# Unit 14's expert gather split into two bounds-checked passes over the lower and upper halves of the expert table

A Trainium2 kernel in raw Bass, reviewed for correctness before it was run.

## The reference

~~~python
import math
import jax
import jax.numpy as jnp
from jax import lax
import numpy as np
D_MODEL = 1024
BATCH = 1
SEQ = 256
DEPTH = 1
HEAD_DIM = 64
DIL_GROUPS = ((128, 1), (512, 4), (2048, 16))
N_DIL_GROUPS = 3
DIL_HEADS = 4
MOBA_HEADS = 8
MOBA_BLOCK = 256
MOBA_TOPK = 3
MOBA_Q_CHUNK = 16
N_SELF_HEADS = N_DIL_GROUPS * DIL_HEADS + MOBA_HEADS
REL_BUCKETS = 32
REL_MAX_DIST = 2048
N_MEM = 256
CROSS_HEADS = 4
CROSS_HEAD_DIM = 128
PEER_HEADS = 8
PEER_N_KEYS = 128
PEER_N_EXPERTS = PEER_N_KEYS * PEER_N_KEYS
PEER_KEY_DIM = 256
PEER_TOPK = 16
PEER_TOKEN_CHUNK = 128
RMS_EPS = 1e-6
NEG_INF = -1e30
DIL_WIDTH = N_DIL_GROUPS * 3 * DIL_HEADS * HEAD_DIM
MOBA_WIDTH = 3 * MOBA_HEADS * HEAD_DIM
GATE_WIDTH = 2 * D_MODEL
IN_COLS = DIL_WIDTH + MOBA_WIDTH + GATE_WIDTH
kernel_name = 'hybrid_dilated_moba_peer_layer'
def rmsnorm(x, g):
    xf = x.astype(jnp.float32)
    y = xf * lax.rsqrt(jnp.mean(xf * xf, axis=-1, keepdims=True) + RMS_EPS)
    return (y * g.astype(jnp.float32)).astype(x.dtype)
def t5_bucket(n):
    max_exact = REL_BUCKETS // 2
    nf = jnp.maximum(n, 1).astype(jnp.float32)
    large = max_exact + (jnp.log(nf / max_exact) / math.log(REL_MAX_DIST / max_exact)
                         * (REL_BUCKETS - max_exact)).astype(jnp.int32)
    large = jnp.minimum(large, REL_BUCKETS - 1)
    return jnp.where(n < max_exact, n, large)
def dilated_group(q, k, v, window, dilation, bias_tab):
    B, S, H, hd = q.shape
    d = dilation
    blk = window // d
    L = S // d
    nb = -(-L // blk)
    Lp = nb * blk
    def to_sub(t):
        return t.reshape(B, L, d, H, hd).transpose(0, 2, 3, 1, 4)
    qs = jnp.pad(to_sub(q), ((0, 0), (0, 0), (0, 0), (0, Lp - L), (0, 0))).reshape(B, d, H, nb, blk, hd)
    def windows(t):
        tp = jnp.pad(to_sub(t), ((0, 0), (0, 0), (0, 0), (blk, Lp - L), (0, 0))).reshape(B, d, H, nb + 1, blk, hd)
        return jnp.concatenate([tp[:, :, :, :-1], tp[:, :, :, 1:]], axis=-2)
    kw = windows(k)
    vw = windows(v)
    logits = jnp.einsum('bdhnqc,bdhnkc->bdhnqk', qs, kw).astype(jnp.float32) * (hd ** -0.5)
    rel = (blk + jnp.arange(blk))[:, None] - jnp.arange(2 * blk)[None, :]
    in_window = (rel >= 0) & (rel <= blk)
    key_sub = (jnp.arange(nb)[:, None] - 1) * blk + jnp.arange(2 * blk)[None, :]
    mask = in_window[None] & (key_sub >= 0)[:, None, :]
    bias = bias_tab[t5_bucket(jnp.clip(rel, 0) * d)].transpose(2, 0, 1).astype(jnp.float32)
    logits = jnp.where(mask, logits + bias[:, None], NEG_INF)
    lse = jax.nn.logsumexp(logits, axis=-1)
    p = jnp.exp(logits - lse[..., None])
    out = jnp.einsum('bdhnqk,bdhnkc->bdhnqc', p, vw.astype(jnp.float32))
    out = out.reshape(B, d, H, Lp, hd)[:, :, :, :L].transpose(0, 3, 1, 2, 4).reshape(B, S, H, hd)
    lse = lse.reshape(B, d, H, Lp)[:, :, :, :L].transpose(0, 3, 1, 2).reshape(B, S, H)
    return out, lse
def moba(q, k, v, bias_tab):
    B, S, H, hd = q.shape
    blk = MOBA_BLOCK
    nblk = -(-S // blk)
    Sp = nblk * blk
    scale = hd ** -0.5
    def prep(t):
        return jnp.pad(t, ((0, 0), (0, Sp - S), (0, 0), (0, 0))).transpose(0, 2, 1, 3)
    qt, kt, vt = prep(q), prep(k), prep(v)
    qb = qt.reshape(B, H, nblk, blk, hd)
    kb = kt.reshape(B, H, nblk, blk, hd)
    vb = vt.reshape(B, H, nblk, blk, hd)
    table_t = bias_tab.T.astype(jnp.float32)
    rel = jnp.arange(blk)[:, None] - jnp.arange(blk)[None, :]
    own_bias = bias_tab[t5_bucket(jnp.clip(rel, 0))].transpose(2, 0, 1).astype(jnp.float32)
    lo = jnp.einsum('bhnqc,bhnkc->bhnqk', qb, kb).astype(jnp.float32) * scale
    lo = jnp.where(rel >= 0, lo + own_bias[:, None], NEG_INF)
    m_own = jnp.max(lo, axis=-1)
    p_own = jnp.exp(lo - m_own[..., None])
    s_own = jnp.sum(p_own, axis=-1).reshape(B, H, Sp)
    acc_own = jnp.einsum('bhnqk,bhnkc->bhnqc', p_own, vb.astype(jnp.float32)).reshape(B, H, Sp, hd)
    m_own = m_own.reshape(B, H, Sp)
    kmean = jnp.mean(kb.astype(jnp.float32), axis=-2)
    gs = jnp.einsum('bhsc,bhnc->bhsn', qt.astype(jnp.float32), kmean)
    q_blk = jnp.arange(Sp) // blk
    gs = jnp.where(jnp.arange(nblk)[None, :] < q_blk[:, None], gs, NEG_INF)
    topk = min(MOBA_TOPK, nblk)
    _, sel = lax.top_k(gs, topk)
    sel_ok = jnp.arange(topk)[None, :] < q_blk[:, None]
    qc_n = MOBA_Q_CHUNK
    nc = Sp // qc_n
    xs = (qt.reshape(B, H, nc, qc_n, hd).transpose(2, 0, 1, 3, 4),
          sel.reshape(B, H, nc, qc_n, topk).transpose(2, 0, 1, 3, 4),
          sel_ok.reshape(nc, qc_n, topk),
          jnp.arange(Sp).reshape(nc, qc_n))
    b_i = jnp.arange(B)[:, None, None, None]
    h_i = jnp.arange(H)[None, :, None, None]
    def past_blocks(args):
        qc, ic, okc, pos = args
        kg = kb[b_i, h_i, ic]
        vg = vb[b_i, h_i, ic]
        lg = jnp.einsum('bhqc,bhqnjc->bhqnj', qc, kg).astype(jnp.float32) * scale
        dist = pos[None, None, :, None, None] - (ic[..., None] * blk + jnp.arange(blk))
        lg = jnp.where(okc[None, None, :, :, None], lg + table_t[h_i[..., None], t5_bucket(dist)], NEG_INF)
        lg = lg.reshape(B, H, qc_n, topk * blk)
        m = jnp.max(lg, axis=-1)
        p = jnp.exp(lg - m[..., None])
        s = jnp.sum(p, axis=-1)
        acc = jnp.einsum('bhqk,bhqkc->bhqc', p, vg.reshape(B, H, qc_n, topk * blk, hd).astype(jnp.float32))
        return acc, s, m
    acc_p, s_p, m_p = lax.map(past_blocks, xs)
    acc_p = acc_p.transpose(1, 2, 0, 3, 4).reshape(B, H, Sp, hd)
    s_p = s_p.transpose(1, 2, 0, 3).reshape(B, H, Sp)
    m_p = m_p.transpose(1, 2, 0, 3).reshape(B, H, Sp)
    m = jnp.maximum(m_own, m_p)
    a_o = jnp.exp(m_own - m)
    a_p = jnp.exp(m_p - m)
    out = (acc_own * a_o[..., None] + acc_p * a_p[..., None]) / (s_own * a_o + s_p * a_p)[..., None]
    return out[:, :, :S].transpose(0, 2, 1, 3).reshape(B, S, H * hd)
def cross_attention(h, m, w_q, w_kv, w_o):
    B, S, _ = h.shape
    M = m.shape[1]
    q = (h @ w_q).reshape(B, S, CROSS_HEADS, CROSS_HEAD_DIM)
    kv = (m @ w_kv).reshape(B, M, 2, CROSS_HEADS, CROSS_HEAD_DIM)
    lg = jnp.einsum('bshc,bmhc->bhsm', q, kv[:, :, 0]).astype(jnp.float32) * (CROSS_HEAD_DIM ** -0.5)
    p = jax.nn.softmax(lg, axis=-1)
    o = jnp.einsum('bhsm,bmhc->bshc', p, kv[:, :, 1].astype(jnp.float32)).reshape(B, S, CROSS_HEADS * CROSS_HEAD_DIM)
    return o.astype(h.dtype) @ w_o
def peer(h, w_q, sub_keys, u, v):
    B, S, D = h.shape
    T = B * S
    hf = h.reshape(T, D)
    q = (hf @ w_q).reshape(T, PEER_HEADS, 2, PEER_KEY_DIM // 2)
    sc = jnp.einsum('thpc,pkc->thpk', q, sub_keys).astype(jnp.float32)
    v1, i1 = lax.top_k(sc, PEER_TOPK)
    cand = (v1[:, :, 0, :, None] + v1[:, :, 1, None, :]).reshape(T, PEER_HEADS, PEER_TOPK * PEER_TOPK)
    cidx = (i1[:, :, 0, :, None] * PEER_N_KEYS + i1[:, :, 1, None, :]).reshape(T, PEER_HEADS, PEER_TOPK * PEER_TOPK)
    top, pos = lax.top_k(cand, PEER_TOPK)
    experts = jnp.take_along_axis(cidx, pos, axis=-1).reshape(T, PEER_HEADS * PEER_TOPK)
    gates = jax.nn.softmax(top, axis=-1).reshape(T, PEER_HEADS * PEER_TOPK)
    C = PEER_TOKEN_CHUNK
    nc = T // C
    def token_block(args):
        xc, ec, gc = args
        a = jax.nn.gelu(jnp.einsum('cd,ced->ce', xc, u[ec]).astype(jnp.float32), approximate=False)
        return jnp.einsum('ce,ced->cd', gc * a, v[ec].astype(jnp.float32))
    y = lax.map(token_block, (hf.reshape(nc, C, D), experts.reshape(nc, C, -1), gates.reshape(nc, C, -1)))
    return y.reshape(B, S, D).astype(h.dtype)
def setup_inputs(seed: int = 0) -> dict:
    key = jax.random.key(seed)
    ks = jax.random.split(key, 20)
    f32 = jnp.float32
    D = D_MODEL
    def nrm(k, shape, scale):
        return jax.random.normal(k, shape, f32) * scale
    def gain(k, shape):
        return 1.0 + 0.05 * jax.random.normal(k, shape, f32)
    wa = DIL_HEADS * HEAD_DIM
    wb = MOBA_HEADS * HEAD_DIM
    wc = CROSS_HEADS * CROSS_HEAD_DIM
    return {
        'x': nrm(ks[0], (BATCH, SEQ, D), 1.0),
        'mem': nrm(ks[1], (BATCH, N_MEM, D), 1.0),
        'rel_bias': nrm(ks[2], (REL_BUCKETS, N_SELF_HEADS), 0.5),
        'g_mix': gain(ks[3], (DEPTH, D)),
        'w_in': nrm(ks[4], (DEPTH, D, IN_COLS), D ** -0.5),
        'b_gate': nrm(ks[5], (DEPTH, GATE_WIDTH), 0.02),
        'w_branch_a': nrm(ks[6], (DEPTH, wa, D), wa ** -0.5),
        'w_branch_b': nrm(ks[7], (DEPTH, wb, D), wb ** -0.5),
        'w_out': nrm(ks[8], (DEPTH, D, D), D ** -0.5),
        'g_cross': gain(ks[9], (DEPTH, D)),
        'g_mem': gain(ks[10], (DEPTH, D)),
        'w_q_cross': nrm(ks[11], (DEPTH, D, wc), D ** -0.5),
        'w_kv_cross': nrm(ks[12], (DEPTH, D, 2 * wc), D ** -0.5),
        'w_o_cross': nrm(ks[13], (DEPTH, wc, D), wc ** -0.5),
        'g_ffn': gain(ks[14], (DEPTH, D)),
        'w_q_peer': nrm(ks[15], (DEPTH, D, PEER_HEADS * PEER_KEY_DIM), D ** -0.5),
        'peer_sub_keys': nrm(ks[16], (DEPTH, 2, PEER_N_KEYS, PEER_KEY_DIM // 2), (PEER_KEY_DIM // 2) ** -0.5),
        'peer_u': nrm(ks[17], (DEPTH, PEER_N_EXPERTS, D), D ** -0.5),
        'peer_v': nrm(ks[18], (DEPTH, PEER_N_EXPERTS, D), 0.5),
        'g_final': gain(ks[19], (D,)),
    }
def reference(x, mem, rel_bias, g_mix, w_in, b_gate, w_branch_a, w_branch_b, w_out,
              g_cross, g_mem, w_q_cross, w_kv_cross, w_o_cross,
              g_ffn, w_q_peer, peer_sub_keys, peer_u, peer_v, g_final):
    B, S, D = x.shape
    for l in range(DEPTH):
        h = rmsnorm(x, g_mix[l])
        proj = h @ w_in[l]
        p_dil = proj[..., :DIL_WIDTH].reshape(B, S, N_DIL_GROUPS, 3, DIL_HEADS, HEAD_DIM)
        p_moba = proj[..., DIL_WIDTH:DIL_WIDTH + MOBA_WIDTH].reshape(B, S, 3, MOBA_HEADS, HEAD_DIM)
        p_gate = proj[..., DIL_WIDTH + MOBA_WIDTH:] + b_gate[l]
        outs = []
        lses = []
        for gi, (win, dil) in enumerate(DIL_GROUPS):
            o, s = dilated_group(p_dil[:, :, gi, 0], p_dil[:, :, gi, 1], p_dil[:, :, gi, 2], win, dil,
                                 rel_bias[:, gi * DIL_HEADS:(gi + 1) * DIL_HEADS])
            outs.append(o)
            lses.append(s)
        wgt = jax.nn.softmax(jnp.stack(lses, axis=0), axis=0)
        o_dil = jnp.sum(wgt[..., None] * jnp.stack(outs, axis=0), axis=0).reshape(B, S, DIL_HEADS * HEAD_DIM).astype(x.dtype)
        o_moba = moba(p_moba[:, :, 0], p_moba[:, :, 1], p_moba[:, :, 2],
                      rel_bias[:, N_DIL_GROUPS * DIL_HEADS:]).astype(x.dtype)
        gates = jax.nn.sigmoid(p_gate.astype(jnp.float32)).astype(x.dtype).reshape(B, S, 2, D)
        merged = gates[:, :, 0] * (o_dil @ w_branch_a[l]) + gates[:, :, 1] * (o_moba @ w_branch_b[l])
        x = x + merged @ w_out[l]
        x = x + cross_attention(rmsnorm(x, g_cross[l]), rmsnorm(mem, g_mem[l]),
                                w_q_cross[l], w_kv_cross[l], w_o_cross[l])
        x = x + peer(rmsnorm(x, g_ffn[l]), w_q_peer[l], peer_sub_keys[l], peer_u[l], peer_v[l])
    return rmsnorm(x, g_final)
_drawn_inputs = setup_inputs
def setup_inputs(seed=0):
    import zlib
    import numpy as np
    out = dict(_drawn_inputs(seed))
    spreads = {}
    factors = {'b_gate': 5.849, 'g_cross': 2.932}
    for name, (base, spread) in spreads.items():
        noise = np.random.default_rng([zlib.crc32(name.encode()), seed]).standard_normal(out[name].shape)
        drawn = base * np.exp(spread * noise) if base else spread * noise
        out[name] = jnp.asarray(drawn.astype(out[name].dtype))
    for name, factor in factors.items():
        out[name] = (out[name] * factor).astype(out[name].dtype)
    return out
~~~

## The kernel before

This version passed the check below.

Parts that the change does not touch are left out, as marked.

~~~python
from contextlib import ExitStack
import numpy as np
import concourse.bass as bass
from concourse import mybir
ALU = mybir.AluOpType
ACT = mybir.ActivationFunctionType
AX = mybir.AxisListType
F32 = mybir.dt.float32
F32R = mybir.dt.float32r
U32 = mybir.dt.uint32
P = 128
D = 1024
S = 256
TILES = S // P
CHUNKS = D // P
HEAD_DIM = 64
DIL_HEADS, DIL_GROUPS = 4, 3
MOBA_HEADS = 8
SELF_HEADS = DIL_HEADS * DIL_GROUPS + MOBA_HEADS
SOFTMAXES = DIL_HEADS + MOBA_HEADS
CROSS_HEADS, CROSS_DIM = 4, 128
PEER_HEADS, PEER_KEYS, TOPK = 8, 128, 16
EPS = 1e-6
MASKED = -1e30
LINE = 383
LINE_PAD = 384
LINE_COPIES = 16
LINE_AFTER = "qkv4"
BIAS_BEHIND = [f"qkv{5 + a}" for a in range(P // LINE_COPIES)]
MEM_AFTER = "qkv3"
MEM_NORM_AT = 4
PAIR_ROWS = [(0, 1, 16), (1, 1, 8), (2, 1, 5), (3, 1, 4), (4, 1, 3), (5, 3, 2), (8, 8, 1)]
PAIRS = sum(n * w for _, n, w in PAIR_ROWS)
BEST_ROWS = [(0, 1, 0, 8), (1, 1, 0, 4), (2, 2, 0, 2), (4, 4, 0, 1)]
OTHER_ROWS = [(0, 1, 8, 8), (1, 1, 4, 4), (2, 1, 2, 3), (3, 1, 2, 2), (4, 1, 1, 2), (5, 3, 1, 1), (8, 8, 0, 1)]
BEST_PAIRS = sum(n * w for _, n, _, w in BEST_ROWS)
PANEL = 2048
GATE_ORDER = [0, 1, 2, 5, 6, 7, 3, 4]
PANELS = ([f"qkv{j}" for j in range(15)] + [f"gate{j}" for j in GATE_ORDER]
          + ["branch_a", "branch_b0", "branch_b1", "kv0", "kv1"] + [f"out{j}" for j in range(4)] + ["kv2", "kv3"]
          + [f"qcross{j}" for j in range(2)] + [f"ocross{j}" for j in range(2)]
          + [f"qpeer{j}" for j in range(PEER_HEADS)])
RAW_RING = 2
SPLIT_RING = 3
RING = 8
GROUP = 2
DIAGS = 4
UNITS = TILES * PEER_HEADS
SLOTS = UNITS * TOPK
BUFFERS = 16
SINGLES_FROM = 8
HALVED = 2
OWN_PLACE_OVER = 2
AHEAD = 2
SOFTMAX_AFTER = 6
QUERIES_FIRST = 3
GATES_AT_SLOT = 5
def over_slots(unit, first, last):
    n = last - first + 1
    return {first + i: [(unit, k) for k in range(16 * i // n, 16 * (i + 1) // n)] for i in range(n)}
ROUTE_AT = {}
for part_of_route in (over_slots(1, 0, 10), over_slots(2, 11, 21), over_slots(3, 26, 37), over_slots(4, 38, 50),
                      over_slots(5, 51, 65), over_slots(6, 66, 79)):
    ROUTE_AT.update(part_of_route)
GATES_AT = {13: 1, 25: 2, 42: 3, 56: 4, 70: 5}
SPLIT_LO_AT = {15: 3, 27: 4, 39: 5, 52: 6, 66: 7}
SPLIT_HI_BEHIND = {4: 3, 11: 4, 17: 5, 23: 6, 30: 7}
QUERY_BEHIND = {8: 3, 14: 4, 20: 5, 27: 6, 34: 7}
SOFTMAX_BEHIND = {3: 2, 8: 3, 17: 4, 23: 5, 31: 6, 38: 7}
LAST_SPLIT = PANELS.index("qpeer2")
OWN_PLACE = SPLIT_RING
QUERY_UNITS = PEER_HEADS - QUERIES_FIRST
ALL_FROM = QUERY_UNITS * TOPK
BANKS = 4
IN_Y = ("turn_mem0", "turn_cross0")
WARMING = 8
LOW_CUT = 1024
OVER_ARENA = {"qpeer0": 16384, "qpeer2": 18432, "qkv2": 12800}
LOADED_EARLY = {"qkv2": None, "qpeer0": None, "qpeer2": None, "qpeer5": 6, "qpeer6": 7, "qpeer7": 1}
EARLY_BEHIND = {"out1": "qpeer0", "kv0": "qpeer5", "kv1": "qpeer6", "kv2": "qpeer2", "qpeer4": "qpeer7"}
RAW_LOADED = [name for name in PANELS if name not in LOADED_EARLY]
FIRST_BUFFERS = [0, 5, 8, 2, 3, 4, 9, 10, 11, 12, 13]
JOINS = {52: 6, 68: 7, ALL_FROM + 5: 1, ALL_FROM + 6: 14, ALL_FROM + 7: 15}
def ring_order():
    waiting, user = list(FIRST_BUFFERS), {}
    buffers, before = [], []
    for n in range(ALL_FROM + TOPK):
        b = JOINS[n] if n in JOINS else waiting.pop(0)
        waiting.append(b)
        buffers.append(b)
        before.append(user.get(b))
        user[b] = n
    return buffers, before
BUFFER_OF_SLOT, SLOT_BEFORE = ring_order()
PLACE_OF = {"ocross1": OWN_PLACE, "qpeer0": PANELS.index("qcross0") % SPLIT_RING,
            "qpeer1": PANELS.index("qcross1") % SPLIT_RING}
LAST_PLACE = PANELS.index("ocross0") % SPLIT_RING
PANEL_BEFORE = {"qpeer0": "qcross0", "qpeer1": "qcross1", "qpeer2": "ocross0"}
def split_place(n):
    if PANELS[n] in PLACE_OF:
        return PLACE_OF[PANELS[n]]
    return n % SPLIT_RING if n < LAST_SPLIT else LAST_PLACE
def place_free_behind(n):
    name = PANELS[n]
    if name == "ocross1":
        return "turn_cross3"
    before = PANEL_BEFORE.get(name, PANELS[n - SPLIT_RING if n < LAST_SPLIT else n - 1])
    return last_product_of_panel(before)
def self_softmax_heads(r):
    if r < DIL_HEADS:
# ... lines 111 to 116 left out
GATE_AFTER_SCORES = {0: 0, 1: 1, 3: 2, 5: 5, 7: 6, 9: 7, 11: 3}
GATE_AFTER_TURN = {5: 4}
IN_QUERIES = (0, 1)
# ... lines 120 to 197 left out
PRODUCTS = product_order()
PLACE = {name: n for n, (name, _) in enumerate(PRODUCTS)}
TAKER = {name: "dve" if e == "both" else e for name, e in PRODUCTS}
# ... lines 201 to 208 left out
def build(nc, x_in, mem_in, rel_bias, panels, keys_in, experts, gain_cols, gain_rows, ident_in,
          onehot_in, mask_in, iota_in, out):
    with ExitStack() as ctx:
        def sb(name, shape, dt=F32):
            return ctx.enter_context(nc.sbuf_tensor(name, shape, dt))
        def sem(name):
            return ctx.enter_context(nc.semaphore(name))
        line_dram = nc.dram_tensor("line_scratch", [LINE_COPIES, SELF_HEADS, LINE_PAD], F32)
        x = sb("x", [P, TILES, D])
        raw = sb("raw", [P, RAW_RING, PANEL])
        with (nc.sbuf_tensor("w_hi", [P, SPLIT_RING, PANEL], F32R) as w_hi,
              nc.sbuf_tensor("w_lo", [P, SPLIT_RING, PANEL], F32R) as w_lo,
              nc.sbuf_tensor("o_hi", [P, CHUNKS, S], F32R) as o_hi,
              nc.sbuf_tensor("o_lo", [P, CHUNKS, S], F32R) as o_lo):
# ... lines 223 to 229 left out
        iota = sb("iota", [P, PAIRS])
        keysT = sb("keysT", [P, 2, PEER_KEYS])
        qpT = sb("qpT", [P, 2, 2, S])
        work = sb("work", [P, TOPK * PAIRS])
        neg_max = sb("neg_max", [P, SOFTMAXES, TILES])
        row_max = sb("row_max", [P, SOFTMAXES, TILES])
        row_sum = sb("row_sum", [P, SOFTMAXES, TILES])
        row_inv = sb("row_inv", [P, SOFTMAXES, TILES])
        c_neg = sb("c_neg", [P, CROSS_HEADS, TILES])
        c_sum = sb("c_sum", [P, CROSS_HEADS, TILES])
        c_inv = sb("c_inv", [P, CROSS_HEADS, TILES])
        sumsq = sb("sumsq", [P, 5, TILES])
        meansq = sb("meansq", [P, 5, TILES])
        root = sb("root", [P, 5, TILES])
        rstd = sb("rstd", [P, 5, TILES])
        spare = sb("spare", [P, 1])
        half_sq = sb("half_sq", [P, 3])
        ffn_sq = sb("ffn_sq", [P, 2 * TILES])
        key_cur = sb("key_cur", [P, 2, PEER_KEYS])
        key_rest = sb("key_rest", [P, 2, PEER_KEYS])
        ranked = sb("ranked", [P, 2, 2, TOPK])
        ranked_i = sb("ranked_i", [P, 2, TOPK], U32)
        pairs = sb("pairs", [P, 2, PAIRS])
        pairs_rest = sb("pairs_rest", [P, PAIRS])
        top = sb("top", [P, TOPK])
        top_at = sb("top_at", [P, TOPK], U32)
        top_atf = sb("top_atf", [P, TOPK])
        expert_f = sb("expert_f", [P, TOPK])
        expert = sb("expert", [P, AHEAD, TOPK], U32)
        neg_top = sb("neg_top", [P, 1])
        top_exp = sb("top_exp", [P, TOPK])
        top_sum = sb("top_sum", [P, 1])
        top_inv = sb("top_inv", [P, 1])
        gate = sb("gate", [P, AHEAD, TOPK])
        dots = sb("dots", [P, TOPK])
        acts = sb("acts", [P, TOPK])
        diag = sb("diag", [P, DIAGS, P])
        last_rows_f = sb("last_rows_f", [P, 2, HALVED])
        last_rows = sb("last_rows", [P, 2, HALVED], U32)
        with (nc.sbuf_tensor("arena_below", [P, 5120], F32),
              nc.sbuf_tensor("own_hi", [P, PANEL], F32R) as own_hi,
              nc.sbuf_tensor("own_lo", [P, PANEL], F32R) as own_lo):
            pass
        arena = sb("arena", [P, 22528])
        def part(at, *shape):
            n = int(np.prod(shape))
            flat = arena[:, at:at + n]
            if len(shape) == 1:
                return flat
            names = "abc"[:len(shape)]
            return flat.rearrange(f"p ({' '.join(names)}) -> p {' '.join(names)}",
                                  **{k: v for k, v in zip(names, shape)})
        qT = part(0, SELF_HEADS // 2, S)
        kT = part(2560, SELF_HEADS // 2, S)
        vv = part(5120, TILES, SELF_HEADS * HEAD_DIM)
        bias = part(7680, SELF_HEADS, S)
        probs = part(12800, SELF_HEADS, 384)
        gates = part(0, 2 * CHUNKS, S)
        probsT = part(7680, 8, 384)
        line = part(18944, LINE_PAD)
        line_mask = part(19328, LINE_PAD)
        onehot = part(19712, LINE_PAD)
        rel_sb = part(20096, SELF_HEADS)
        keys_rows = part(20160, 2, PEER_KEYS)
        mem_rows = part(20480, TILES, D)
        qcT = part(0, CROSS_HEADS, S)
        c_probs = part(1024, CROSS_HEADS, TILES * S)
        c_probsT = part(3072, 2, TILES * S)
        cross_xn = part(5120, TILES, D)
        ckT = part(9216, CROSS_HEADS, S)
        cV = part(10240, TILES, CROSS_HEADS * CROSS_DIM)
        pick = work[:].rearrange("p (k c) -> p k c", k=TOPK)
        ring = part(0, RING, 2 * D)
        scores = arena[:, 16384:16384 + TILES * PEER_HEADS * 2 * PEER_KEYS]
        h_rows = part(20480, TILES, D)
        g_ffn_row = part(17408, D)
        g_final_row = raw[:, RAW_LOADED.index("qpeer4") % RAW_RING, 0:D]
        LATE = [2 * SPLIT_RING, 2 * SPLIT_RING + 1] + [
            i * SPLIT_RING + j for j in (PLACE_OF["qpeer0"], PLACE_OF["qpeer1"], LAST_PLACE) for i in range(2)]
        def at_buffer(b):
            return ring[:, b, :] if b < RING else late_ring[:, LATE[b - RING], :]
        def buffer_of(u, s):
            first = isinstance(u, int) and u < QUERY_UNITS
            return BUFFER_OF_SLOT[u * TOPK + s if first else ALL_FROM + s]
        def slot(u, s):
            return at_buffer(buffer_of(u, s))
        low_half, high_half = slice(0, P // 2), slice(P // 2, P)
        unused_raw = raw[:, (RAW_LOADED.index("qpeer4") + 1) % RAW_RING, :]
        crossed, nothing = unused_raw[:, 0:D], unused_raw[:, D:D + P]
        last_squares = slot(UNITS - 1, 0)[:, 0:D]
        gained = slot(UNITS - 1, 1)[:, 0:512]
        def landed_count(u, s):
            if isinstance(u, int) and u < QUERY_UNITS:
                n = u * TOPK + s
                return 16 * BUFFER_OF_SLOT[:n + 1].count(BUFFER_OF_SLOT[n])
            before = BUFFER_OF_SLOT[:ALL_FROM].count(BUFFER_OF_SLOT[ALL_FROM + s])
            return u * 16 + 16 * (before - QUERY_UNITS + 1)
        def query_rows(h, t):
            return qpT[:, h % 2, :, (1 - t) * P:(2 - t) * P]
        def split_parts(n):
            place = split_place(n)
            return (own_hi[:], own_lo[:]) if place == OWN_PLACE else (w_hi[:, place, :], w_lo[:, place, :])
        def raw_panel(n):
            name = PANELS[n]
            if name not in LOADED_EARLY:
                return raw[:, RAW_LOADED.index(name) % RAW_RING, :]
            if name in OVER_ARENA:
                return part(OVER_ARENA[name], PANEL)
            return at_buffer(LOADED_EARLY[name])
        ps = ctx.enter_context(nc.psum_tensor("ps", [P, BANKS, 512], F32))
        y = ctx.enter_context(nc.psum_tensor("y", [P, TILES, D], F32))
        first_in = sem("first_in")
        spare_set = sem("spare_set")
        small_in = sem("small_in")
        x_loaded = [sem(f"x_loaded{t}") for t in range(TILES)]
        mem_loaded = sem("mem_loaded")
        panel_in = [sem(f"panel_in{i}") for i in range(RAW_RING)]
        early_in = {name: sem(f"early_in_{name}") for name in LOADED_EARLY}
        w_hi_ready = sem("w_hi_ready")
        w_lo_ready = sem("w_lo_ready")
        high_ready = sem("high_ready")
        line_out = sem("line_out")
        bias_in = sem("bias_in")
        rows_in = sem("rows_in")
        final_row_in = sem("final_row_in")
        product_ready = sem("product_ready")
        taken = {"act": sem("taken_act"), "dve": sem("taken_dve")}
# ... lines 357 to 376 left out
        late_exp_ready = sem("late_exp_ready")
        late_o_out = sem("late_o_out")
        late_o_ready = sem("late_o_ready")
        c_inv_ready = sem("c_inv_ready")
        c_probs_ready = [sem(f"c_probs_ready{t}") for t in range(TILES)]
        ffn_sq_ready = sem("ffn_sq_ready")
        ffn_mean_ready = sem("ffn_mean_ready")
        ffn_root_ready = sem("ffn_root_ready")
        ffn_rstd_ready = sem("ffn_rstd_ready")
        h_rows_ready = sem("h_rows_ready")
        route_step = sem("route_step")
        top_ready = sem("top_ready")
        top_exp_ready = sem("top_exp_ready")
        gate_step = sem("gate_step")
        gate_taken = sem("gate_taken")
        weights_ready = sem("weights_ready")
        experts_ready = sem("experts_ready")
        first_experts_ready = sem("first_experts_ready")
        first_step = sem("first_step")
        rest_step = sem("rest_step")
        slot_in = [sem(f"slot_in{i}") for i in range(BUFFERS)]
        slot_free = sem("slot_free")
        dots_ready = sem("dots_ready")
        acts_ready = sem("acts_ready")
        diag_ready = sem("diag_ready")
        final_ready = sem("final_ready")
        nothing_set = sem("nothing_set")
        crossed_out = sem("crossed_out")
        crossed_summed = sem("crossed_summed")
        last_rows_step = sem("last_rows_step")
        last_rows_ready = sem("last_rows_ready")
        last_down_in = [sem(f"last_down_in{i}") for i in range(HALVED)]
        last_dot = sem("last_dot")
        last_act = sem("last_act")
        last_diag = sem("last_diag")
        first_half_summed = sem("first_half_summed")
        half_sq_ready = sem("half_sq_ready")
        first_sq_ready = sem("first_sq_ready")
        last_root_ready = sem("last_root_ready")
        last_rstd_ready = sem("last_rstd_ready")
        scaled_by_gain = sem("scaled_by_gain")
        last_scaled = sem("last_scaled")
        out_done = sem("out_done")
        def bank(name):
            return y[:, 0, 0:512] if name in IN_Y else ps[:, PLACE[name] % BANKS, :]
        gate_now, gate_next = gate[:, 0, :], gate[:, 1, :]
        NORM = {"mix": 0, "mem": 1, "cross": 2, "final": 3}
        FFN = 4
        SMALL = 5
        def gate_pair(j):
            if j in IN_QUERIES:
                return qpT[:, j, :, :]
            return gates[:, 2 * j:2 * j + 2, :]
        def merged(c):
            return gates[:, c:c + 2, :]
        def late_scores(h, n):
            return y[:, 1, h * S:(h + n) * S]
        def late_o(i):
            return c_probs[:, i, 0:S].rearrange("p (k c) -> p k c", k=2)
        def wait_apart(eng, semaphore, value):
            eng.wait_ge(semaphore, value)
# ... lines 438 to 440 left out
        def _(sp):
# ... lines 442 to 460 left out
            for n, name in enumerate(PANELS):
# ... lines 462 to 467 left out
                if name in EARLY_BEHIND:
                    early = EARLY_BEHIND[name]
                    last_use = "cross_o1_1" if early == "qpeer7" else f"probs_t{SELF_HEADS - 1}"
                    sp.wait_ge(product_ready, PLACE[last_use] + 1)
                    sp.dma_start(raw_panel(PANELS.index(early)), panels[PANELS.index(early)]
                                 ).then_inc(early_in[early], 16)
                if name == LINE_AFTER:
                    sp.wait_ge(taken["dve"], taken_count("line"))
                    sp.dma_start(line_dram.ap().rearrange("q h c -> h q c"),
                                 line[0:SELF_HEADS].unsqueeze(1).to_broadcast([SELF_HEADS, LINE_COPIES, LINE_PAD])
                                 ).then_inc(line_out, 16)
# ... lines 479 to 489 left out
        def _(pe):
            def begin(name):
                n = PLACE[name]
                if n >= BANKS and PRODUCTS[n - BANKS][0] not in IN_Y:
                    before = PRODUCTS[n - BANKS][0]
                    pe.wait_ge(taken[TAKER[before]], taken_count(before))
                return bank(name)
            def panel(name):
# ... lines 498 to 500 left out
            def split_product(dst, stationary, moving, first, last):
                pe.matmul(dst, stationary[0], moving[0], start=first, stop=False)
                pe.matmul(dst, stationary[0], moving[1], start=False, stop=False)
                return pe.matmul(dst, stationary[1], moving[0], start=False, stop=last)
# ... lines 505 to 550 left out
            def first_product():
                high, low = split_parts(0)
                b = begin("qkv0")
                def add(weights, moving, k, first=False, last=False):
                    for blk in range(2):
                        at = k * S + blk * P
# ... lines 557 to 769 left out
            def use_group(u, t, g):
                pe.wait_ge(diag_ready, u * (TOPK // GROUP) + (g + 1))
                for s in range(g * GROUP, (g + 1) * GROUP):
                    row = slot(u, s)
                    for half in range(2):
                        at = D + half * 512
                        mm = pe.matmul(y[:, t, half * 512:(half + 1) * 512], diag[:, s % DIAGS, :],
                                       row[:, at:at + 512], start=False, stop=False,
                                       skip_group_check=True)
                    mm.then_inc(slot_free, 1)
            def key_score(h):
                b = begin(f"key_score{h}")
# ... lines 782 to 825 left out
            def use_pair(u, t, g):
                wait_apart(pe, diag_ready, u * (TOPK // GROUP) + (g + 1))
                a, b = g * GROUP, g * GROUP + 1
                for half in range(2):
# ... lines 830 to 834 left out
                    for rows, to in ((low_half, high_half), (high_half, low_half)):
                        across = pe.matmul(ps[to, 2 * t + half, :], diag[rows, b % DIAGS, rows], slot(u, b)[rows, down],
                                           start=False, stop=False, skip_group_check=True)
                straight.then_inc(slot_free, 1)
                across.then_inc(slot_free, 1)
            def sum_crossed(t):
                pe.wait_ge(crossed_out, t + 1)
# ... lines 842 to 859 left out
            for s in range(SINGLES_FROM, TOPK):
# ... lines 861 to 864 left out
                for half in range(2):
# ... lines 866 to 868 left out
                    if s == TOPK - 1 and half == 0:
                        mm.then_inc(first_half_summed, 1)
                mm.then_inc(slot_free, 1)
        @block.scalar
        def _(act):
# ... lines 874 to 899 left out
            def took(instruction):
                instruction.then_inc(taken["act"], 1)
            def squares(stage, rows):
                n = NORM[stage]
                for t in range(TILES):
# ... lines 905 to 1064 left out
            def weigh(u, g):
# ... lines 1066 to 1077 left out
                if not isinstance(u, int) or u or g * GROUP >= DIAGS - GROUP:
                    act.wait_ge(slot_free, u * TOPK + (GROUP * (g + 1) - DIAGS))
                for s in range(g * GROUP, (g + 1) * GROUP):
                    i = nc.scalar.activation(diag[:, s % DIAGS, :], ident[:], ACT.Copy, scale=acts[:, s:s + 1])
# ... lines 1082 to 1150 left out
            def take_crossed(t):
                act.wait_ge(slot_free, (PEER_HEADS if t == 0 else UNITS - 1) * TOPK)
                if t:
                    act.wait_ge(crossed_summed, t)
# ... lines 1155 to 1175 left out
            nc.scalar.activation(last_squares[:, 0:512], y[:, 1, 0:512], ACT.Square, scale=D ** -0.5,
                                 accum_out=half_sq[:, 0:1]).then_inc(half_sq_ready, 1)
            act.wait_ge(slot_free, UNITS * TOPK)
            nc.scalar.activation(last_squares[:, 512:D], y[:, 1, 512:D], ACT.Square, scale=D ** -0.5,
                                 accum_out=half_sq[:, 1:2]).then_inc(half_sq_ready, 1)
# ... lines 1181 to 1191 left out
        def _(dve):
# ... lines 1193 to 1206 left out
            def inverse_roots(stage):
# ... lines 1208 to 1213 left out
                dve.wait_ge(rstd_ready, n + 1)
            def normalise(stage, rows, xn):
                inverse_roots(stage)
                for t in range(TILES):
# ... lines 1218 to 1234 left out
            i.then_inc(xn_ready, 1)
            nc.vector.tensor_scalar(half_b[:], gains[:, 32:48], 0.5, None, ALU.mult).then_inc(half_b_ready, 1)
            for c in range(2):
                b = take(f"turn_mix{c}")
# ... lines 1239 to 1390 left out
            STEPS = 14
            def after_step(u, k):
                wait_apart(dve, route_step, u * STEPS + (k - STEPS))
            def route_step_of(u, k):
# ... lines 1395 to 1441 left out
                elif k == 9:
                    after_step(u, 9)
                    nc.vector.max(top[:, 8:16], pairs_rest[:])
                    nc.vector.tensor_scalar(neg_top[:], top[:, 0:1], -1.0, None, ALU.mult).then_inc(route_step, 1)
                elif k == 10:
                    after_step(u, 10)
# ... lines 1448 to 1465 left out
                elif k == 15:
                    after_step(u, 14)
                    flat = expert[:].rearrange("p a b -> p (a b)")
                    nc.vector.tensor_copy(flat[:, bass.ds((u % AHEAD) * TOPK, TOPK)], expert_f[:]
                                          ).then_inc(experts_ready, 1)
            now = scores[:, 0:2 * PEER_KEYS].rearrange("p (a k) -> p a k", a=2)
            best, rest = slice(0, TOPK // 2), slice(TOPK // 2, TOPK)
# ... lines 1473 to 1492 left out
            def route_best():
# ... lines 1494 to 1516 left out
                dve.wait_ge(first_step, 10)
                nc.vector.tensor_copy(expert[:, 0, best], expert_f[:, best]).then_inc(first_experts_ready, 1)
            def route_others():
                nc.vector.match_replace(key_rest[:, 0, :], ranked[:, 0, 0, best], now[:, 0, :], -3e38)
# ... lines 1521 to 1538 left out
                nc.vector.max(top[:, rest], pairs_rest[:])
                nc.vector.tensor_scalar(neg_top[:], top[:, 0:1], -1.0, None, ALU.mult).then_inc(rest_step, 1)
                dve.wait_ge(rest_step, 7)
                nc.vector.max_index(top_at[:, rest], top[:, rest], pairs_rest[:]).then_inc(top_ready, 1)
# ... lines 1543 to 1550 left out
                dve.wait_ge(rest_step, 11)
                nc.vector.tensor_copy(expert[:, 0, rest], expert_f[:, rest]).then_inc(experts_ready, 1)
            def gate_weights(u):
                dve.wait_ge(top_exp_ready, u + 1)
# ... lines 1555 to 1560 left out
            def dot(u, t, s):
                dve.wait_ge(slot_in[buffer_of(u, s)], landed_count(u, s))
                row = slot(u, s)[:, 0:D]
                i = nc.vector.tensor_tensor_reduce(row, row, h_rows[:, t, :], 1.0, 0.0, ALU.mult,
# ... lines 1565 to 1569 left out
            def last_weight_diag(s):
                dve.wait_ge(last_act, s - SINGLES_FROM + 1)
                dve.wait_ge(slot_free, (UNITS - 1) * TOPK + s - DIAGS + 1)
                nc.vector.tensor_scalar(diag[:, s % DIAGS, :], ident[:], acts[:, s:s + 1], gate_now[:, s:s + 1],
                                        ALU.mult, ALU.mult).then_inc(last_diag, 1)
            def use_unit(u, t, routed=True):
                for s in range(TOPK):
# ... lines 1577 to 1604 left out
            for half in range(2):
                nc.vector.tensor_scalar(last_rows_f[:, half, :], expert_f[:, TOPK - HALVED:], 2.0, float(half),
                                        ALU.mult, ALU.add).then_inc(last_rows_step, 1)
            dve.wait_ge(last_rows_step, 2)
            nc.vector.tensor_copy(last_rows[:].rearrange("p a b -> p (a b)"),
# ... lines 1610 to 1625 left out
            for s in range(TOPK):
# ... lines 1627 to 1629 left out
                if s == SINGLES_FROM:
                    dve.wait_ge(gate_taken, UNITS)
                if s >= SINGLES_FROM:
                    last_weight_diag(s)
            n = NORM["final"]
            dve.wait_ge(half_sq_ready, 1)
            nc.vector.tensor_scalar(half_sq[:, 2:3], half_sq[:, 0:1], EPS, None, ALU.add
                                    ).then_inc(first_sq_ready, 1)
            nc.vector.tensor_tensor(gained, y[:, 1, 0:512], g_final_row[:, 0:512], ALU.mult
                                    ).then_inc(scaled_by_gain, 1)
            dve.wait_ge(last_root_ready, 1)
            nc.vector.reciprocal(rstd[:, n, 1:2], root[:, n, 1:2]).then_inc(last_rstd_ready, 1)
            dve.wait_ge(last_rstd_ready, 1)
            nc.vector.scalar_tensor_tensor(x[:, 1, 512:D], y[:, 1, 512:D], rstd[:, n, 1:2], g_final_row[:, 512:D],
                                           ALU.mult, ALU.mult).then_inc(final_ready, 1)
        @block.gpsimd
        def _(pool):
            nc.gpsimd.memset(spare[:], 1.0).then_inc(spare_set, 1)
            nc.gpsimd.memset(qpT[:, 0, 0, :], 1.0).then_inc(warm_set, 1)
            pool.wait_ge(w_hi_ready, 1)
            high, low = (p[:, LOW_CUT:] for p in split_parts(0))
            nc.gpsimd.tensor_tensor(low, raw_panel(0)[:, LOW_CUT:], high.bitcast(F32), ALU.subtract
                                    ).then_inc(first_low_ready, 1)
            for r in range(SOFTMAXES):
                pool.wait_ge(row_inv_ready, r + 1)
                s0, n = self_slots(r)[0], len(self_slots(r))
                for t in range(TILES):
                    pr = probs[:, s0:s0 + n, t * P:t * P + (t + 1) * P]
                    i = nc.gpsimd.tensor_scalar(pr, pr, row_inv[:, r, t:t + 1], None, ALU.mult)
                i.then_inc(probs_ready, 1)
            for j in range(8):
                pool.wait_ge(taken["act"], taken_count(f"gate{j}"))
                g = gate_pair(j)
                nc.gpsimd.tensor_scalar(g, g, 0.5, 0.5, ALU.mult, ALU.add).then_inc(gates_ready, 1)
            for c in range(4):
                pool.wait_ge(taken["dve"], taken_count(f"branchB{c}"))
                m = merged(2 * c)
                nc.gpsimd.tensor_tensor(m, m, gates[:, CHUNKS + 2 * c:CHUNKS + 2 * c + 2, :], ALU.add
                                        ).then_inc(merged_sum, 1)
            for c in range(4):
                pool.wait_ge(merged_hi, c + 1)
                nc.gpsimd.tensor_tensor(o_lo[:, 2 * c:2 * c + 2, :], merged(2 * c),
                                        o_hi[:, 2 * c:2 * c + 2, :].bitcast(F32), ALU.subtract
                                        ).then_inc(merged_ready, 1)
            for i in range(2):
                pool.wait_ge(taken["act"], taken_count(f"cross_o{i}_1"))
                pool.wait_ge(late_o_out, i + 1)
                nc.gpsimd.tensor_tensor(o_lo[:, 2 * i:2 * i + 2, P:S], late_o(i),
                                        o_hi[:, 2 * i:2 * i + 2, P:S].bitcast(F32), ALU.subtract
                                        ).then_inc(late_o_ready, 1)
            def issue(u, s, parity):
                nc.gpsimd.indirect_dma_start(
                    out=slot(u, s), out_offset=None, in_=experts,
                    in_offset=bass.IndirectOffsetOnAxis(ap=expert[:, parity, s:s + 1], axis=0),
                ).then_inc(slot_in[buffer_of(u, s)], 16)
            for u in range(QUERY_UNITS):
                for s in range(TOPK):
                    n = u * TOPK + s
                    if n == 0:
                        pool.wait_ge(late_o_ready, 2)
                        pool.wait_ge(first_experts_ready, 1)
                    elif s == (TOPK // 2 if u == 0 else 0):
                        pool.wait_ge(experts_ready, u + 1)
                    if n == OWN_PLACE_OVER:
                        pool.wait_ge(product_ready, PLACE["ocross1_1"] + 1)
                    if n == FIRST_BUFFERS.index(10):
                        pool.wait_ge(product_ready, PLACE["qpeer0_1"] + 1)
                    if n == FIRST_BUFFERS.index(12):
                        pool.wait_ge(product_ready, PLACE["qpeer1_1"] + 1)
                    if n in JOINS:
                        early = [name for name in LOADED_EARLY if LOADED_EARLY[name] == JOINS[n]][0]
                        pool.wait_ge(w_lo_ready, PANELS.index(early) + 1)
                    if SLOT_BEFORE[n] is not None:
                        wait_apart(pool, slot_free, SLOT_BEFORE[n] + 1)
                    issue(u, s, u % AHEAD)
            def issue_half(i, half, landed):
                nc.gpsimd.indirect_dma_start(
                    out=slot(UNITS - 1, TOPK - HALVED + i)[:, half * D:(half + 1) * D], out_offset=None,
                    in_=experts.rearrange("e (h d) -> (e h) d", h=2),
                    in_offset=bass.IndirectOffsetOnAxis(ap=last_rows[:, half, i:i + 1], axis=0),
                ).then_inc(landed, 16)
            def gather_unit(u, parity, joins=(), last=TOPK):
                pool.wait_ge(experts_ready, u + 1)
                for s in range(last):
                    n = ALL_FROM + s
                    if n in joins:
                        pool.wait_ge(product_ready, PLACE[f"qpeer{PEER_HEADS - 1}"] + 1)
                    elif joins and n < min(joins):
                        wait_apart(pool, slot_free, SLOT_BEFORE[n] + 1)
                    else:
                        wait_apart(pool, slot_free, u * TOPK + (s + 1 - BUFFERS))
                    issue(u, s, parity)
            gather_unit(QUERY_UNITS, QUERY_UNITS % AHEAD, [n for n in JOINS if n >= ALL_FROM])
            with pool.Fori(QUERY_UNITS + 1, UNITS - AHEAD, AHEAD) as u:
                for k in range(AHEAD):
                    gather_unit(u + k, (QUERY_UNITS + 1 + k) % AHEAD)
            gather_unit(UNITS - 2, UNITS % AHEAD)
            gather_unit(UNITS - 1, (UNITS - 1) % AHEAD, last=TOPK - HALVED)
            pool.wait_ge(last_rows_ready, 1)
            for i in range(HALVED):
                s = TOPK - HALVED + i
                wait_apart(pool, slot_free, (UNITS - 1) * TOPK + (s + 1 - BUFFERS))
                issue_half(i, 0, slot_in[buffer_of(UNITS - 1, s)])
            for i in range(HALVED):
                issue_half(i, 1, last_down_in[i])
VALUE_PANELS = {2, 5, 8, 13, 14}
def copy_kv(copy, j, b, ckT, cV):
    if j < 2:
        return copy(ckT[:, 2 * j:2 * j + 2, :].rearrange("p a b -> p (a b)"), b)
    return copy(cV[:, :, (j - 2) * S:(j - 1) * S], b.rearrange("p (t c) -> p t c", t=TILES))
def copy_qkv(copy, j, b, qT, kT, vv):
    if j < 9:
        kind, four = j % 3, j // 3
    else:
        kind, four = (j - 9) // 2, 3 + (j - 9) % 2
    if kind == 2:
        return copy(vv[:, :, four * S:(four + 1) * S], b.rearrange("p (t c) -> p t c", t=TILES))
    dst = (qT, kT)[kind]
    return copy(dst[:, 2 * four:2 * four + 2, :].rearrange("p a b -> p (a b)"), b)
def self_o_high(copy, r, b, o_hi):
    lo = HEAD_DIM * (r % 2)
    return copy(o_hi[lo:lo + HEAD_DIM, r // 2, :], b[lo:lo + HEAD_DIM, 0:S])
def self_o_low(tensor_tensor, r, b, o_hi, o_lo):
    lo = HEAD_DIM * (r % 2)
    return tensor_tensor(o_lo[lo:lo + HEAD_DIM, r // 2, :], b[lo:lo + HEAD_DIM, 0:S],
                         o_hi[lo:lo + HEAD_DIM, r // 2, :].bitcast(F32), ALU.subtract)
def distance_buckets():
# ... lines 1757 to 1760 left out
def shape_constants():
# ... lines 1762 to 1764 left out
    for at in range(LINE):
# ... lines 1766 to 1769 left out
        for head in range(SELF_HEADS):
            group = head // DIL_HEADS
            seen = (dist <= 128, dist % 4 == 0, dist % 16 == 0)[group] if group < DIL_GROUPS else True
            if seen:
                mask[head, at] = 0.0
# ... lines 1775 to 1779 left out
def kernel(**inputs):
# ... lines 1781 to 1790 left out
    assert panels.shape == (len(PANELS), P, PANEL)
    gain_cols = np.concatenate([a[g].reshape(-1, P).T for g in ("g_mem", "g_mix", "g_cross", "g_ffn", "b_gate")], axis=1)
    ident, onehot, mask, iota = shape_constants()
    arrays = {
        "x": a["x"], "mem": a["mem"], "rel_bias": a["rel_bias"], "panels": panels, "keys": a["peer_sub_keys"][0],
        "experts": np.concatenate([a["peer_u"][0], a["peer_v"][0]], axis=1),
        "gain_cols": np.ascontiguousarray(gain_cols),
        "gain_rows": np.stack([a["g_ffn"][0], a["g_final"]]),
        "ident": ident, "onehot": onehot, "mask": mask, "iota": iota,
    }
    arrays = {f"in_{k}": np.ascontiguousarray(v) for k, v in arrays.items()}
    nc = bacc.Bacc("TRN2", target_bir_lowering=False, num_devices=1)
    args = [nc.dram_tensor(k, v.shape, mybir.dt.from_np(v.dtype), kind="ExternalInput").ap()
            for k, v in arrays.items()]
    out = nc.dram_tensor("out", a["x"].shape, F32, kind="ExternalOutput").ap()
# ... lines 1806 to 1809 left out
~~~

## The change

For the last-but-one routing unit, each of the sixteen expert slots is filled by two indirect gathers instead of one. The first fetches only rows below `LOWER_EXPERTS`. The second uses a copy of the indices in which lower rows are moved past the table's end, so it fetches only the upper rows. Rows outside each bound are skipped, so every partition gets exactly one expert row, and `landed_count` is raised by 16 from that unit on to cover the extra completion.

~~~diff
--- before.py
+++ after.py
@@ -54,8 +54,10 @@
 AHEAD = 2
 SOFTMAX_AFTER = 6
 QUERIES_FIRST = 3
 GATES_AT_SLOT = 5
+TWICE_UNIT = 14
+LOWER_EXPERTS = PEER_KEYS * PEER_KEYS // 2
 def over_slots(unit, first, last):
     n = last - first + 1
     return {first + i: [(unit, k) for k in range(16 * i // n, 16 * (i + 1) // n)] for i in range(n)}
 ROUTE_AT = {}
@@ -265,8 +267,9 @@
         acts = sb("acts", [P, TOPK])
         diag = sb("diag", [P, DIAGS, P])
         last_rows_f = sb("last_rows_f", [P, 2, HALVED])
         last_rows = sb("last_rows", [P, 2, HALVED], U32)
+        upper = sb("upper", [P, TOPK], U32)
         with (nc.sbuf_tensor("arena_below", [P, 5120], F32),
               nc.sbuf_tensor("own_hi", [P, PANEL], F32R) as own_hi,
               nc.sbuf_tensor("own_lo", [P, PANEL], F32R) as own_lo):
             pass
@@ -313,8 +316,10 @@
             return BUFFER_OF_SLOT[u * TOPK + s if first else ALL_FROM + s]
         def slot(u, s):
             return at_buffer(buffer_of(u, s))
         low_half, high_half = slice(0, P // 2), slice(P // 2, P)
+        upper_f = row_max[:].rearrange("p a b -> p (a b)")[:, 0:TOPK]
+        spare_rows = neg_max[:].rearrange("p a b -> p (a b)")[:, 0:TOPK]
         unused_raw = raw[:, (RAW_LOADED.index("qpeer4") + 1) % RAW_RING, :]
         crossed, nothing = unused_raw[:, 0:D], unused_raw[:, D:D + P]
         last_squares = slot(UNITS - 1, 0)[:, 0:D]
         gained = slot(UNITS - 1, 1)[:, 0:512]
@@ -322,9 +327,10 @@
             if isinstance(u, int) and u < QUERY_UNITS:
                 n = u * TOPK + s
                 return 16 * BUFFER_OF_SLOT[:n + 1].count(BUFFER_OF_SLOT[n])
             before = BUFFER_OF_SLOT[:ALL_FROM].count(BUFFER_OF_SLOT[ALL_FROM + s])
-            return u * 16 + 16 * (before - QUERY_UNITS + 1)
+            twice = 16 if isinstance(u, int) and u >= TWICE_UNIT else 0
+            return u * 16 + 16 * (before - QUERY_UNITS + 1) + twice
         def query_rows(h, t):
             return qpT[:, h % 2, :, (1 - t) * P:(2 - t) * P]
         def split_parts(n):
             place = split_place(n)
@@ -403,8 +409,9 @@
         nothing_set = sem("nothing_set")
         crossed_out = sem("crossed_out")
         crossed_summed = sem("crossed_summed")
         last_rows_step = sem("last_rows_step")
+        upper_step = sem("upper_step")
         last_rows_ready = sem("last_rows_ready")
         last_down_in = [sem(f"last_down_in{i}") for i in range(HALVED)]
         last_dot = sem("last_dot")
         last_act = sem("last_act")
@@ -1718,13 +1725,35 @@
                         wait_apart(pool, slot_free, SLOT_BEFORE[n] + 1)
                     else:
                         wait_apart(pool, slot_free, u * TOPK + (s + 1 - BUFFERS))
                     issue(u, s, parity)
+            def issue_within(u, s, rows, last_row):
+                nc.gpsimd.indirect_dma_start(
+                    out=slot(u, s), out_offset=None, in_=experts,
+                    in_offset=bass.IndirectOffsetOnAxis(ap=rows[:, s:s + 1], axis=0),
+                    bounds_check=last_row, oob_is_err=False,
+                ).then_inc(slot_in[buffer_of(u, s)], 16)
+            def gather_unit_twice(u, parity):
+                pool.wait_ge(experts_ready, u + 1)
+                rows = expert[:, parity, :]
+                nc.gpsimd.tensor_copy(upper_f, rows).then_inc(upper_step, 1)
+                pool.wait_ge(upper_step, 1)
+                nc.gpsimd.tensor_scalar(spare_rows, upper_f, float(LOWER_EXPERTS),
+                                        float(2 * LOWER_EXPERTS), ALU.is_lt, ALU.mult).then_inc(upper_step, 1)
+                pool.wait_ge(upper_step, 2)
+                nc.gpsimd.tensor_tensor(upper_f, upper_f, spare_rows, ALU.add).then_inc(upper_step, 1)
+                pool.wait_ge(upper_step, 3)
+                nc.gpsimd.tensor_copy(upper[:], upper_f).then_inc(upper_step, 1)
+                pool.wait_ge(upper_step, 4)
+                for s in range(TOPK):
+                    wait_apart(pool, slot_free, u * TOPK + (s + 1 - BUFFERS))
+                    issue_within(u, s, rows, LOWER_EXPERTS - 1)
+                    issue_within(u, s, upper, 2 * LOWER_EXPERTS - 1)
             gather_unit(QUERY_UNITS, QUERY_UNITS % AHEAD, [n for n in JOINS if n >= ALL_FROM])
             with pool.Fori(QUERY_UNITS + 1, UNITS - AHEAD, AHEAD) as u:
                 for k in range(AHEAD):
                     gather_unit(u + k, (QUERY_UNITS + 1 + k) % AHEAD)
-            gather_unit(UNITS - 2, UNITS % AHEAD)
+            gather_unit_twice(UNITS - 2, UNITS % AHEAD)
             gather_unit(UNITS - 1, (UNITS - 1) % AHEAD, last=TOPK - HALVED)
             pool.wait_ge(last_rows_ready, 1)
             for i in range(HALVED):
                 s = TOPK - HALVED + i
~~~

## The check

The check is the build for the chip, then a run in the instruction-level simulator with its race detector on. The run must end, and the outputs must be finite and agree with the reference within bounds. The ways it can end:

A. it passes
B. a data race: two accesses to the same memory (SBUF, PSUM or DRAM) that nothing orders, a PSUM bank conflict among them
C. a semaphore race: a wait that different increments can meet, or an increment or clear that is not ordered with a wait and can change what the wait sees
D. deadlock or hang: instructions wait on each other for ever, whether the build finds the cycle, the simulator stops, or the run times out
E. NaN or inf turns up in an output or on the way
F. wrong values: finite, but they differ from the reference by more than the check allows
G. a read of memory that was never written or still holds another tile's data, or an access out of bounds
H. the build refuses the kernel: no space, an operand or instruction that the hardware rules do not allow, or a check of the builder such as low-precision accumulation
I. the chip stops the program with an error

## The review, before the run

**Two gathers into one slot (least trusted).** For each `s`, `gather_unit_twice` waits for `slot_free` once. It then issues `issue_within(u, s, rows, LOWER_EXPERTS - 1)` and `issue_within(u, s, upper, 2 * LOWER_EXPERTS - 1)`.

Both have `out=slot(u, s)`, the same [128, 2048] region. No wait stands between them, and the only completion wait is DVE's, after both. The Trainium skill's DMA page says that two DMAs on one queue are not ordered in their writes and that only the completion semaphore orders them. By declared destination this is an unordered write against a write.

The defence is that the written rows are complementary:
- Index 5000 passes the bound 8191. In `upper` it becomes 21384, which exceeds 16383 and is skipped.
- Index 9000 is skipped by the first pass and kept by the second.
- At the edges, 8191 goes only to the first pass and 8192 only to the second.

No byte is really written twice. That helps only if the detector records the rows actually written after the bounds check. If it records the instruction's `out` pattern, the pair overlaps on all 128 partitions. The kernel elsewhere gives separate semaphores to DMAs on one queue (`last_down_in[i]`, `x_loaded[t]`), which suggests that queue order alone is not relied on here.

**`slot_in` counts.** Unit 14 adds 32 to each of its sixteen buffers instead of 16. `landed_count` adds 16 for an integer `u >= 14`, so unit 14 waits for both completions. Unit 15's single gathers and its `issue_half(i, 0, ...)` land exactly 16 later.

Unit 13 and earlier are unchanged. The wait is on the full total, so one completion alone cannot meet it. Unit 15 cannot add early, because its issue waits for `slot_free` of unit 14.

**Integer test.** If DVE used unit 14 through a loop register, the +16 would be lost. That loop is not shown. Unit 14 has nothing left to route two ahead, `use_unit` has `routed=True` as a default, and the Pool loop stops at `UNITS - AHEAD`. An integer call for unit 14 is therefore likely.

**Slot reuse.** `u * TOPK + (s + 1 - BUFFERS)` equals 13·16 + s + 1, so unit 13's use of the same buffer is over. This matches `gather_unit`.

**Index arithmetic.** The chain is copy to F32, `is_lt` times 16384, add, copy to U32. Each step waits on `upper_step` 1 to 4, and all values stay below 24576, which is exact in fp32. The DMAs read `upper` only after the fourth increment.

**`expert` parity.** Unit 14 uses parity 0, ordered by `pool.wait_ge(experts_ready, u + 1)`. Unit 15 writes parity 1, and no unit 16 follows.

**Borrowed scratch.** `upper_f` and `spare_rows` cover 16 of the 24 columns of `row_max` and `neg_max`. Their softmax use ended before `row_inv_ready`, for which Pool already waited in its first loop, and before `experts_ready`. No later use is visible.

**Space and semaphores.** `upper` adds 64 bytes per partition and one semaphore is added. The visible tensors come to about 195 KB. The skill's SBUF page gives about 208 KiB usable, though some allocations are hidden.

**Values and unwritten reads.** A skipped row keeps the old slot contents until the other pass fills it. With skip semantics each of the 128 rows is filled exactly once before `dot` reads it. A clamping or zero-writing bounds check would give wrong values, but `oob_is_err=False` is plainly meant as a skip.

**Deadlock.** Pool waits only on its own four steps and on signals that were already awaited before the change.

Everything except the pair of writes closes. That pair is safe in data, but no semaphore orders it.

A 0.38, B 0.51, C 0.03, D 0.01, E 0.01, F 0.02, G 0.01, H 0.02, I 0.01

Forecast: B

## The result

The version failed with a data race.

~~~text
RaceCondition: Single-core race (core 0)
WRITE(late_ring) without proper synchronization with prior op WRITE(late_ring) that updates slot_in13 to 256, but this WRITE only waited on slot_in13 >= 240. Both are SDMA packets (numbered per (queue, engine) ring, over the whole run, in the order their producers registered them): prior is packets on SWDGE queue 0 (qPoolDynamic) engines 0,1,2,3,4,5,6,7,8,9,10,11,12,13,14,15 (#224 on engine 0); current is packets on SWDGE queue 0 (qPoolDynamic) engines 0,1,2,3,4,5,6,7,8,9,10,11,12,13,14,15 (#225 on engine 0): same ring (engine 0), but no packet from #224 up to (not including) #225 carries DMB  [cut]
Prior Instruction I-6978 :  PL DMACopy out=[dt.float32@late_ring_set+10240:[[16384, 128], [1, 2048]]] in=[dt.float32@in_experts_set:[[2048, 16384], [1, 2048]], dt.uint32@expert_set:[[32, 128], [1, 1]], R[Pool_val_8191_6976]] queue=qPoolDynamic mode=Copy oob_is_err=False cce_op=AluOpType.bypass single_packet=False ant_dge_precooked=False  update:S[slot_in13]+=16
Current Instruction I-6981 :  PL DMACopy out=[dt.float32@late_ring_set+10240:[[16384, 128], [1, 2048]]] in=[dt.float32@in_experts_set:[[2048, 16384], [1, 2048]], dt.uint32@upper_set:[[16, 128], [1, 1]], R[Pool_val_16383_6979]] queue=qPoolDynamic mode=Copy oob_is_err=False cce_op=AluOpType.bypass single_packet=False ant_dge_precooked=False  update:S[slot_in13]+=16
~~~

## The repair

A later version passed the same check. Against the failing version:

~~~diff
--- before.py
+++ after.py
@@ -50,18 +50,19 @@
 BUFFERS = 16
 SINGLES_FROM = 8
 HALVED = 2
 OWN_PLACE_OVER = 2
 AHEAD = 2
 SOFTMAX_AFTER = 6
 QUERIES_FIRST = 3
 GATES_AT_SLOT = 5
 TWICE_UNIT = 14
+UPPER_BEHIND = 6
 LOWER_EXPERTS = PEER_KEYS * PEER_KEYS // 2
 def over_slots(unit, first, last):
     n = last - first + 1
     return {first + i: [(unit, k) for k in range(16 * i // n, 16 * (i + 1) // n)] for i in range(n)}
 ROUTE_AT = {}
 for part_of_route in (over_slots(1, 0, 10), over_slots(2, 11, 21), over_slots(3, 26, 37), over_slots(4, 38, 50),
                       over_slots(5, 51, 65), over_slots(6, 66, 79)):
     ROUTE_AT.update(part_of_route)
 GATES_AT = {13: 1, 25: 2, 42: 3, 56: 4, 70: 5}
@@ -1726,34 +1727,40 @@
                     else:
                         wait_apart(pool, slot_free, u * TOPK + (s + 1 - BUFFERS))
                     issue(u, s, parity)
             def issue_within(u, s, rows, last_row):
                 nc.gpsimd.indirect_dma_start(
                     out=slot(u, s), out_offset=None, in_=experts,
                     in_offset=bass.IndirectOffsetOnAxis(ap=rows[:, s:s + 1], axis=0),
                     bounds_check=last_row, oob_is_err=False,
                 ).then_inc(slot_in[buffer_of(u, s)], 16)
+            def upper_part(u, s):
+                wait_apart(pool, slot_in[buffer_of(u, s)], landed_count(u, s) - 16)
+                issue_within(u, s, upper, 2 * LOWER_EXPERTS - 1)
             def gather_unit_twice(u, parity):
                 pool.wait_ge(experts_ready, u + 1)
                 rows = expert[:, parity, :]
                 nc.gpsimd.tensor_copy(upper_f, rows).then_inc(upper_step, 1)
                 pool.wait_ge(upper_step, 1)
                 nc.gpsimd.tensor_scalar(spare_rows, upper_f, float(LOWER_EXPERTS),
                                         float(2 * LOWER_EXPERTS), ALU.is_lt, ALU.mult).then_inc(upper_step, 1)
                 pool.wait_ge(upper_step, 2)
                 nc.gpsimd.tensor_tensor(upper_f, upper_f, spare_rows, ALU.add).then_inc(upper_step, 1)
                 pool.wait_ge(upper_step, 3)
                 nc.gpsimd.tensor_copy(upper[:], upper_f).then_inc(upper_step, 1)
                 pool.wait_ge(upper_step, 4)
                 for s in range(TOPK):
                     wait_apart(pool, slot_free, u * TOPK + (s + 1 - BUFFERS))
                     issue_within(u, s, rows, LOWER_EXPERTS - 1)
-                    issue_within(u, s, upper, 2 * LOWER_EXPERTS - 1)
+                    if s >= UPPER_BEHIND:
+                        upper_part(u, s - UPPER_BEHIND)
+                for s in range(TOPK - UPPER_BEHIND, TOPK):
+                    upper_part(u, s)
             gather_unit(QUERY_UNITS, QUERY_UNITS % AHEAD, [n for n in JOINS if n >= ALL_FROM])
             with pool.Fori(QUERY_UNITS + 1, UNITS - AHEAD, AHEAD) as u:
                 for k in range(AHEAD):
                     gather_unit(u + k, (QUERY_UNITS + 1 + k) % AHEAD)
             gather_unit_twice(UNITS - 2, UNITS % AHEAD)
             gather_unit(UNITS - 1, (UNITS - 1) % AHEAD, last=TOPK - HALVED)
             pool.wait_ge(last_rows_ready, 1)
             for i in range(HALVED):
                 s = TOPK - HALVED + i
~~~

## Which parts matter

Each of these was run through the same check:

- only the part of the repair at lines 59 to 59 (from `LOWER_EXPERTS = PEER_KEYS * PEER_KEYS // 2`) of the failing version: failed with a data race, as before
- only the part of the repair at lines 1735 to 1735 (from `def gather_unit_twice(u, parity):`) of the failing version: failed with a data race, as before
- the repair without its part at lines 1750 to 1750 (from `issue_within(u, s, upper, 2 * LOWER_EXPERTS - 1)`) of the failing version: failed with a data race, as before

## Why

**The fault.** In `gather_unit_twice` the loop body issues two indirect gathers with the same destination, back to back:

`issue_within(u, s, rows, LOWER_EXPERTS - 1)`
`issue_within(u, s, upper, 2 * LOWER_EXPERTS - 1)`

Both write `out=slot(u, s)`. The only wait in the loop body is `wait_apart(pool, slot_free, u * TOPK + (s + 1 - BUFFERS))`. It frees the slot from unit 13's use and orders the first gather, but nothing orders the second gather behind the first.

**The numbers.** The message names `slot_in13` and `late_ring` at offset 10240.
- `qcross1` is panel 35, so `PLACE_OF["qpeer1"]` is 35 % 3 = 2. `LATE[5]` is then 3 + 2 = 5, and 5 · 2048 = 10240, which is buffer 13.
- `ring_order` gives buffer 13 to n = 10, 21, 32, 43, 55 and 67 below `ALL_FROM` = 80, and then to n = 80. Buffer 13 is therefore slot 0 of every unit from 5 on.
- Six early uses and one in each of units 5 to 13 make 15 completions, or 240. `landed_count(13, 0)` is also 208 + 32 = 240.

For unit 14, slot 0, Pool waits for `slot_free` 14·16 + 1 − 16 = 209. That increment follows the use of unit 13's slot 0, and through it Pool knows `slot_in13` >= 240. The first gather raises the semaphore to 256. The second is issued still knowing only 240, as the tool says: "updates slot_in13 to 256, but this WRITE only waited on slot_in13 >= 240". The bounds 8191 and 16383 in the two printed instructions match the lower and upper pass. Both print the full 128 × 2048 pattern as `out`. Sharing a ring does not help, because no packet between them carries a barrier.

DVE's wait for 272 (256 plus the `twice` term) orders the reader behind both gathers, but not the gathers against each other.

**The repair.** The lines that remove the fault are the new wait and its calls. `upper_part` does `wait_apart(pool, slot_in[buffer_of(u, s)], landed_count(u, s) - 16)` before the upper gather. For slot 0 this waits for 272 − 16 = 256, exactly the value that was missing. The replaced line 1750 and the second `for` loop then issue every upper gather through `upper_part`. This puts a real wait between the two writes, so it orders them and does not merely quiet the detector.

The runs agree. The constant alone and the unused function alone both still race. The repair without the change at line 1750 still races as well, since the old unordered call stays in place.

`UPPER_BEHIND = 6` keeps the upper gathers issued in the first loop six slots behind the lower ones, so that Pool need not stall on each landing. Calling `upper_part(u, s)` directly after each lower gather should also pass (not run). The index arithmetic, `upper_step`, `landed_count` and the borrowed scratch are unchanged in the version that passed.

**Not settled.** The message does not say whether the detector could ever have credited the skipped rows. It reports the pair as it stands. No run gives the order or the bytes actually written in the failing version.

## On a chip

Probably only the checker objects: by the index arithmetic each partition's row is in bounds for exactly one of the two gathers, so if an out-of-bounds row is really skipped, the two touch different bytes and their order does not matter. The repaired version's correct values support skipping by the upper gather in the simulator; whatever the lower gather leaves in a row it should skip is overwritten there and does not show. Nothing shown states what a chip does with such a row. If the chip did write it, the race would be real, because the Trainium skill's DMA page says two DMAs on one queue are not ordered in their writes.

## The review in hindsight

The review forecast B and named the pair that raced. The deciding step was that both gathers have `out=slot(u, s)` with no wait between them, joined to "If it records the instruction's `out` pattern, the pair overlaps on all 128 partitions."

Two steps were weaker than the code allowed.

The appeal to `last_down_in[i]` and `x_loaded[t]` proves little. Separate semaphores there let a reader wait for each transfer, and do not show how two writes to one place must be ordered. Better evidence was in the rest of the Pool program: the other gathers shown whose destination overlaps that of an earlier gather follow a wait that covers the earlier landing, and the second `issue_within` does not.

The review also counted `slot_in` only for the reader. Counting it for the second writer gives 240 known against 256 needed on buffer 13, which is the tool's own sentence. That count would have put numbers on the missing order, which the review had already stated; it would not have settled whether skipped rows count as written. The chances stayed close, at 0.51 against 0.38, because the review left open whether data-dependent skipping counts as disjointness.

## What to carry to other kernels

When a change makes two DMAs fill one buffer, count the completion semaphore for the second writer as well as for the reader. A reader that waits for the sum of both does not order the writes between themselves, and neither does a shared queue. Rows that are disjoint only through index values and bounds checks did not satisfy the race detector here, so wait for the first DMA's full increment before issuing the second, staggering the pairs if the stall matters. When staggering, check that DMAs in flight together do not share the semaphore being waited on; here each buffer has its own.
